# A change to a kernel

A Trainium2 kernel in raw Bass. Each change is traced through the code before it is run; then its result is given, and at the end why.

## The inputs

From the reference program:

~~~python
D_MODEL = 1024
BATCH = 1
SEQ = 256
DEPTH = 2
GDN_HEADS = 4
GDN_DK = 64
GDN_DV = 64
GDN_QK_W = GDN_HEADS * GDN_DK
GDN_V_W = GDN_HEADS * GDN_DV
GDN_QKV_W = 2 * GDN_QK_W + GDN_V_W
GDN_CONV = 4
GDN_CHUNK = 64
S5_WIDTH = 256
S5_GROUP_CH = 16
S5_GROUPS = S5_WIDTH // S5_GROUP_CH
S5_STATE = 64
DIFF_HEADS = 4
DIFF_DQK = 64
DIFF_DV = 2 * DIFF_DQK
DIFF_QK_W = DIFF_HEADS * 2 * DIFF_DQK
DIFF_V_W = DIFF_HEADS * DIFF_DV
Q_BLOCK = 128
MIX_WIDTH = GDN_V_W + S5_WIDTH + DIFF_V_W
IN_SIZES = (GDN_QKV_W, GDN_V_W, GDN_HEADS, GDN_HEADS, S5_WIDTH, DIFF_QK_W, DIFF_QK_W, DIFF_V_W)
IN_WIDTH = sum(IN_SIZES)
PEER_HEADS = 8
PEER_DQ = 128
PEER_DHALF = PEER_DQ // 2
N_KEYS = 128
N_EXPERTS = N_KEYS * N_KEYS
PEER_TOPK = 16
PEER_BLOCK = 128
NORM_EPS = 1e-6
kernel_name = "hybrid_gdn_s5_diffattn_peer"
~~~

The reference program's inputs, by name, type and shape:

~~~text
x: float32 [1, 256, 1024]
norm1_g: float32 [2, 1024]
w_in: float32 [2, 1024, 2824]
gdn_conv_w: float32 [2, 4, 768]
gdn_a_log: float32 [2, 4]
gdn_dt_bias: float32 [2, 4]
gdn_norm_g: float32 [2, 64]
s5_lambda_re: float32 [2, 16, 64]
s5_lambda_im: float32 [2, 16, 64]
s5_b_re: float32 [2, 16, 64, 16]
s5_b_im: float32 [2, 16, 64, 16]
s5_c_re: float32 [2, 16, 16, 64]
s5_c_im: float32 [2, 16, 16, 64]
s5_d: float32 [2, 256]
s5_log_step: float32 [2, 16]
s5_glu_w: float32 [2, 256, 512]
s5_glu_b: float32 [2, 512]
diff_lq1: float32 [2, 64]
diff_lk1: float32 [2, 64]
diff_lq2: float32 [2, 64]
diff_lk2: float32 [2, 64]
diff_norm_g: float32 [2, 128]
w_out: float32 [2, 1024, 1024]
norm2_g: float32 [2, 1024]
peer_wq: float32 [2, 1024, 1024]
peer_keys: float32 [2, 8, 2, 128, 64]
peer_u: float32 [2, 16384, 1024]
peer_v: float32 [2, 16384, 1024]
final_g: float32 [1024]
~~~

## The kernel

This version passes the check below. Parts that the changes do not touch are left out, as marked.

~~~python
from contextlib import ExitStack
import numpy as np
import concourse.bass as bass
from concourse import mybir
P = 128
D = 1024
KT = D // P
SEQ = 256
TB = SEQ // P
DEPTH = 2
HEADS = 4
DK = 64
CONV = 4
QKV = 3 * HEADS * DK
CT = QKV // P
GROUPS, GCH, NSTATE = 16, 16, 64
MT = GROUPS * NSTATE // P
# ... lines 18 to 41 left out
NI = DEPTH * TB
# ... lines 43 to 46 left out
def fields(*pairs):
    at, out = 0, {}
    for name, n in pairs:
        out[name] = (at, at + n)
        at += n
    return out, at
COLS, NCOLS = fields(("g1", KT), ("conv", CT * CONV), ("lre", MT), ("lim", MT), ("lst", MT), ("dsk", 2),
                     ("wab", KT * 8), ("bre", 2 * P), ("bim", 2 * P), ("cre", MT * 32), ("cim", MT * 32),
                     ("glu", 2 * 512))
HELD_COLS = COLS["cre"][0]
ROWS, NROWS = fields(("alog", HEADS), ("dt", HEADS), ("gng", DK), ("lq1", 64), ("lk1", 64), ("lq2", 64),
                     ("lk2", 64), ("dng", DV2), ("glb", 512), ("laminit", 1), ("lamrest", 1),
# ... lines 59 to 65 left out
        self.sem, self.per = sem, per
    def __call__(self, i, k):
        return self.sem, i * self.per + k
def place(i, slot):
    return slot if i != 1 else 2 + (slot - 32) * 117.0 / 88.0
class Stages:
    def __init__(self, *parts):
        self.parts = [[part, 0.0] for part in parts]
    def advance(self, limit):
        while self.parts:
            part = min(self.parts, key=lambda one: one[1])
            if part[1] > limit:
                return
            part[1] = next(part[0], END)
def build(nc, x, w_blocks, cols_d, rows_d, keys_d, u_tab, v_tab, cst_d, fin_d, out):
    with ExitStack() as ctx:
        _build(nc, ctx, x, w_blocks, cols_d, rows_d, keys_d, u_tab, v_tab, cst_d, fin_d, out)
def _build(nc, ctx, x, w_blocks, cols_d, rows_d, keys_d, u_tab, v_tab, cst_d, fin_d, out):
    def sb(name, shape, dt=F32):
        return ctx.enter_context(nc.sbuf_tensor(name, shape, dt))[(slice(None),) * len(shape)]
    def signal(name, per=1):
        return Signal(ctx.enter_context(nc.semaphore(name)), per)
    def bc(a, shape):
        return a.broadcast_to(shape)
    h = sb("h", [P, TB, D])
    hn = sb("hn", [P, D])
    hnT = sb("hnT", [P, KT, P])
    cst = sb("cst", [P, NCST])
    rows = sb("rows", [P, HELD_ROWS])
    cols = sb("cols", [P, HELD_COLS])
    keysT = sb("keysT", [P, PH, NKEY])
    scores = sb("scores", [P, PH, 2, NKEY])
    phase_c = sb("phase_c", [P, MT, P])
    phase_s = sb("phase_s", [P, MT, P])
    cz = sb("cz", [P, 3, MT, 32])
    raw = sb("raw", [P, CT, P + CONV - 1])
    keyT = sb("keyT", [P, 3, 2, P])
    zbuf = sb("zbuf", [P, 256])
    zg = sb("zg", [P, 256])
    vbuf = sb("vbuf", [P, TB, 512])
    kT = sb("kT", [P, HEADS, SEQ])
    uT = sb("uT", [P, 2, P])
    sbd = sb("sbd", [P, 2, P])
    gd = sb("gd", [P, 8 * 512])
# ... lines 110 to 116 stand in the diff
    def col(name):
        return cols[:, COLS[name][0]:COLS[name][1]]
    def row(name):
        return rows[:, ROWS[name][0]:ROWS[name][1]]
    def const(name):
        return cst[:, CST[name][0]:CST[name][1]]
    ident, tri, negT, negq, perm = const("ident"), const("tri"), const("negT"), const("negq"), const("perm")
    zeros, two0, qmask = const("zeros"), const("two0"), const("qmask")
    zq = cst[:, CST["zeros"][0]:CST["negq"][1]]
    lev = const("lev").rearrange("p (l i) -> p l i", l=LEVELS)
    iota = const("iota")
    def heads4(a):
        return a.rearrange("p (h i) -> p h i", h=HEADS)
    places = [gd[:, 512 * i:512 * i + 512] for i in range(8)]
    LT, QK, XM, ML0, ML1, TIT, dec, TI = (heads4(m) for m in places)
    ltqk = gd[:, 0:1024].rearrange("p (k h i) -> p k h i", k=2, h=HEADS)
    MLs = (ML0, ML1)
    convm = gd[:, 0:3072].rearrange("p (n i) -> p n i", n=CT * CONV)
    gbc = TI
    nat = raw.rearrange("p c t -> p (c t)")[:, 0:QKV]
    kb = hn[:, 0:256]
    qT = heads4(hn[:, 512:1024])
    qpT = gd[:, 1024:2048].rearrange("p (h t) -> p h t", h=PH)
    convd = keyT[:, :, :, :].rearrange("p k g t -> p (k g) t")
    s5b = [sa[:, 512 * i:512 * i + 512].rearrange("p (m r t) -> p m r t", m=2, r=2) for i in range(5)]
    s5y = sa[:, 2560:2816].rearrange("p (c t) -> p c t", c=2)
    s5w = sa[:, 2816:3072].rearrange("p (c t) -> p c t", c=2)
    gtmp = sa[:, 0:256]
    aos = sa[:, 0:512]
# ... lines 146 to 152 stand in the diff
    unew = zbuf
    def probs(t):
        return sa[:, 0:1024 * (t + 1)].rearrange("p (h m k) -> p h m k", h=HEADS, m=2)
    cand = sel[:, 0:512].rearrange("p (h a b) -> p h a b", h=2, a=TOPK)
    cand1 = sel[:, 0:512].rearrange("p (h n) -> p h n", h=2)
    scur2 = sel[:, 512:1024].rearrange("p (h a n) -> p h a n", h=2, a=2)
    cand2 = sel[:, 1024:1536].rearrange("p (h n) -> p h n", h=2)
    onehot = sel[:, 512:1536].rearrange("p (g k n) -> p g k n", g=4, k=TOPK)
    sm = [0]
# ... lines 162 to 168 stand in the diff
    pw = [(tiny(8), tiny(8)), (tiny(8), tiny(8))]
    carry = tiny(2 * MT).rearrange("p (r m) -> p r m", r=2)
    first = tiny(2 * MT).rearrange("p (r m) -> p r m", r=2)
    ab = tiny(8)
    tail = tiny(3 * CT).rearrange("p (c t) -> p c t", c=CT)
    beta, hbeta, gg, ga, gb_, ea, ngc, eg = (tiny(4) for _ in range(8))
    qkn, gss, dss = tiny(8), tiny(4), tiny(4)
    nlam, lsum = tiny(1), tiny(2)
    mx = tiny(8).rearrange("p (m h) -> p m h", m=2)
    zsum = tiny(8).rearrange("p (m h) -> p m h", m=2)
    rz = tiny(8).rearrange("p (m h) -> p m h", m=2)
    lrz = tiny(4)
    sv = tiny(64).rearrange("p (h a k) -> p h a k", h=2, a=2)
    si = tiny(64, U32).rearrange("p (h a k) -> p h a k", h=2, a=2)
    sif = tiny(64)
    tv = tiny(32).rearrange("p (h k) -> p h k", h=2)
    tp = tiny(32, U32).rearrange("p (h k) -> p h k", h=2)
    ab_u = tiny(64, U32)
    ab_f = tiny(64)
    eij = tiny(64)
    idf, idT = tiny(32), tiny(32)
    ids = [tiny(32, U32) for _ in range(2)]
    idv = [tiny(32, U32) for _ in range(3)]
    gate = tiny(32).rearrange("p (h k) -> p h k", h=2)
    gz, rgz = tiny(2), tiny(2)
# ... lines 194 to 199 stand in the diff
    xp = ps[:, 0:2, :].rearrange("p b n -> p (b n)")
    yp = ps[:, 2:4, :].rearrange("p b n -> p (b n)")
    hp = ps[:, 6:8, :].rearrange("p b n -> p (b n)")
# ... lines 203 to 209 stand in the diff
    v_in = [signal(f"v_in{s}") for s in range(VRING)]
    cst_ready = signal("cst_ready")
    sd_ready = signal("sd_ready", 2)
    rstd_ready = signal("rstd_ready")
    hn1_ready = signal("hn1_ready")
    hn2_ready = signal("hn2_ready")
    tr_done = signal("tr_done", 6)
    trT_ready = signal("trT_ready", 6)
    chunk_done = signal("chunk_done", NC)
    u_done = signal("u_done")
    fill_act = signal("fill_act", 6)
    convm_ready = signal("convm_ready")
    step_ready = signal("step_ready")
    half_angle = signal("half_angle")
    sines_ready = signal("sines_ready")
    tables_ready = signal("tables_ready")
    lam_sum = signal("lam_sum")
    lam_exp = signal("lam_exp")
# ... lines 228 to 237 left out
    y_done = signal("y_done", 4)
# ... lines 239 to 270 left out
    gout_done = signal("gout_done")
# ... lines 272 to 294 left out
    gelu_arg = signal("gelu_arg")
    gelu_tanh = signal("gelu_tanh")
    w_ready = signal("w_ready")
    v_used = signal("v_used")
    y_read = signal("y_read")
    pool_gate = signal("pool_gate")
    final_ss = signal("final_ss")
    final_ready = signal("final_ready")
    def rounds(i):
        return (3 * (i // 2),) if i % 2 == 0 else (3 * (i // 2) + 1, 3 * (i // 2) + 2)
    def round_heads(i, r):
        return (0, HEADS) if i % 2 == 0 else (2 * (r - 3 * (i // 2) - 1), 2)
    block = ctx.enter_context(nc.Block())
    @block.sync
# ... lines 309 to 319 stand in the diff
                sp.wait_ge(*sc_done(1, 2))
                params(1)
            for c, (name, half) in enumerate(CHUNKS):
                q = i * NC + c
                if q >= WRING:
                    sp.wait_ge(chunk_done.sem, q - WRING + 1)
                if name == "glu":
                    src = cols_d[i // TB, :, COLS["glu"][0]:COLS["glu"][1]]
                else:
                    src = w_blocks[(i // TB) * NB + BLOCKS.index(name), :, 1024 * half:1024 * half + 1024]
                sp.dma_start(wring[:, q % WRING, :, :].rearrange("p k c -> p (k c)"), src
                             ).then_inc(w_in[q % WRING].sem, 16)
# ... lines 332 to 337 stand in the diff
        sp.dma_start(g2, fin_d).then_inc(fin_in.sem, 16)
        sp.wait_ge(final_ready.sem, 1)
        sp.dma_start(out[0, 0:P, :], hn[:, :]).then_inc(out_done.sem, 16)
        sp.wait_ge(final_ready.sem, 2)
        sp.dma_start(out[0, P:2 * P, :], hnT[:, :, :].rearrange("p k t -> p (k t)")).then_inc(out_done.sem, 16)
        sp.wait_ge(out_done.sem, TB * 16)
    @block.tensor
    def _(pe):
        def mm(o, a, b, start=True):
            return nc.tensor.matmul(o, a, b, start=start, stop=True, skip_group_check=True)
        def turn(o, a):
            return nc.tensor.transpose(o, a, ident)
        def turn_mix(banks):
            for b, o in enumerate(banks):
# ... lines 352 to 370 left out
        def bu(i, j):
            r = slice(32 * j, 32 * j + 32)
            for m in range(2):
                for c, name in enumerate(("bre", "bim")):
                    ins = mm(M2[:, (2 * m + c) * P:(2 * m + c + 1) * P],
                             col(name).rearrange("p (c n) -> p c n", c=2)[r, m, :], uT[r, m, :])
            ins.then_inc(bu_done.sem, 1)
        def y_part(i, j):
            pe.wait_ge(*s5_ready(i, j + 1))
            A, B = s5b[3], s5b[4]
            for m in range(2):
                o = M2[32 * j:32 * j + 32, m * P:(m + 1) * P]
                mt = j + 4 * m
                mm(o, cz[:, 0, mt, :], A[:, m, 0, :])
                mm(o, cz[:, 1, mt, :], B[:, m, 1, :], False)
                mm(o, cz[:, 2, mt, :], A[:, m, 1, :], False)
                ins = mm(o, cz[:, 2, mt, :], B[:, m, 0, :], False)
            ins.then_inc(y_done.sem, 1)
# ... lines 389 to 401 left out
            for g in range(4):
                src = pr[:, g, 0, :] if i % 2 == 0 else pr[:, h0 + g // 2, 0, (g % 2) * P:(g % 2 + 1) * P]
                ins = turn(o[:, g * P:(g + 1) * P], src)
            ins.then_inc(pT_done.sem, 1)
        def mix(i):
            t, layer = i % 2, i // 2
            yield place(i, 36)
            pe.wait_ge(*hn1_ready(i, 1))
            if i > 0:
                pe.wait_ge(*sc_ready(i, 0))
            turn_mix((M0, M1))
            yield place(i, 38)
            pe.wait_ge(*trT_ready(i, 1))
            fill(i, "u", 0, M2, True)
# ... lines 416 to 422 stand in the diff
            for c in range(4):
                yield place(i, 40 + c)
                fill(i, f"qkv{c // 2}", c % 2, M0[:, 256 * (c // 2):256 * (c // 2) + 256], c == 0)
                if c == 1:
                    yield place(i, 41.5)
                    pe.wait_ge(*fill_act(i, 1))
                    bu(i, 0)
            yield place(i, 43.5)
            pe.wait_ge(*bu_ready(i, 1))
            bu(i, 1)
            for half in range(2):
                yield place(i, 44 + half)
                fill(i, "qkv2", half, M1[:, 0:256], True)
            yield place(i, 46)
# ... lines 437 to 526 left out
            if t == 1:
                yield place(i, 64)
                pe.wait_ge(*fill_act(i, 6))
                pe.wait_ge(sbd_ready.sem, layer + 1)
# ... lines 531 to 557 left out
            if t == 1:
                pe.wait_ge(inter_ready.sem, layer + 1)
# ... lines 560 to 568 left out
            ins.then_inc(gout_done.sem, 1)
            if t == 0:
                pe.wait_ge(kd_ready.sem, layer + 1)
# ... lines 572 to 576 left out
            if t == 0:
                pe.wait_ge(sbd_ready.sem, layer + 1)
# ... lines 579 to 614 left out
        def y_part_first(i):
            pe.wait_ge(*bu_ready(i, 2))
            if i % 2 == 0:
                pe.wait_ge(tables_ready.sem, i // 2 + 1)
# ... lines 619 to 626 left out
        def attention(i):
            t = i % 2
            rs = rounds(i)
            yield place(i, 66.8)
            pe.wait_ge(*yT_ready(i, 1))
            mm(M2, two0, row("glb"))
            w = chunk_in(i, "glu", 0)
            for k in range(2):
                ins = mm(M2, s5w[:, k, :], w[:, 2 * k:2 * k + 2, :].rearrange("p k c -> p (k c)"), False)
            ins.then_inc(chunk_done.sem, 1)
            yield place(i, 69)
            pe.wait_ge(*glu_out(i, 1))
            pe.wait_ge(*fill_act(i, 6))
            if t == 1:
                pe.wait_ge(inter_ready.sem, i // 2 + 1)
            scores_of(i, rs[0], *round_heads(i, rs[0]))
            if t == 1:
                yield place(i, 71.3)
                pe.wait_ge(att_exp.sem, rs[0] + 1)
                scores_of(i, rs[1], *round_heads(i, rs[1]))
                yield place(i, 74.3)
                pe.wait_ge(att_exp.sem, rs[1] + 1)
                turn_probs(i, rs[0], *round_heads(i, rs[0]), M3)
            yield place(i, 76.3)
            turn_probs(i, rs[-1], *round_heads(i, rs[-1]), M2)
            yield place(i, 78.2)
            pe.wait_ge(pT_ready.sem, rs[-1] + 1)
            for hd in range(HEADS):
                for kb_ in range(t + 1):
                    ins = mm(M3[:, hd * P:(hd + 1) * P], pT[:, hd * (t + 1) + kb_, :],
                             vbuf[:, kb_, hd * P:(hd + 1) * P], kb_ == 0)
            ins.then_inc(ao_done.sem, 1)
# ... lines 659 to 675 left out
        stages = Stages(mix(0), attention(0))
        stages.advance(END - 1)
        for n in range(NP + 1):
            if n % 4 == 0 and n < NP:
                b = n // 4
                stages = Stages(mix(b + 1), attention(b + 1)) if b + 1 < NI else Stages()
# ... lines 682 to 684 left out
                for half in range(2):
                    ins = mm(bank(half), perm, hn[:, 512 * half:512 * half + 512])
                ins.then_inc(xp_ready.sem, 1)
            for j in range(PAIR):
                if n > 0 and j % 4 == 3:
                    values(n - 1, j // 4)
                stages.advance(PAIR * (n % 4) + j)
            if n % 4 == 3:
                stages.advance(END - 1)
    @block.vector
    def _(dve):
        V = nc.vector
        fence = V.drain
        def add_y(b):
# ... lines 699 to 714 stand in the diff
            V.tensor_scalar(kk_, th, float(1.0 / (2.0 * np.pi)), magic, ALU.mult, ALU.add)
            fence()
            V.tensor_scalar(zz, xr, 1.0 / 128.0, None, ALU.mult)
            V.tensor_scalar(kk_, kk_, magic, None, ALU.subtract)
            fence()
            turn_parts = (6.28125, 0.0019340515136718750, 2.0 * np.pi - 6.28125 - 0.0019340515136718750)
            V.tensor_scalar(em1, zz, 1.0 / 9.0, 1.0, ALU.mult, ALU.add)
            for part in turn_parts:
                V.scalar_tensor_tensor(th, kk_, -float(part), th, ALU.mult, ALU.add)
                fence()
            V.tensor_scalar(th, th, -float(np.float32(3.1415925)), float(np.float32(3.1415925)), ALU.max, ALU.min)
            fence()
            V.scalar_tensor_tensor(c2, th, -1.0, th, ALU.mult, ALU.max)
            V.tensor_scalar(s2, th, 0.5, None, ALU.mult)
            fence()
            V.tensor_scalar(c2, c2, -0.5, float(np.float32(np.pi / 2)), ALU.mult, ALU.add).then_inc(half_angle.sem, 1)
            yield 6
            for n in range(8, 0, -1):
                V.tensor_tensor(em1, em1, zz, ALU.mult)
                fence()
                if n > 1:
                    V.tensor_scalar(em1, em1, 1.0 / n, 1.0, ALU.mult, ALU.add)
                    fence()
            yield 8
            for _ in range(7):
                V.scalar_tensor_tensor(em1, em1, 2.0, em1, ALU.add, ALU.mult)
                fence()
            V.tensor_scalar(mag, em1, 1.0, None, ALU.add)
            dve.wait_ge(sines_ready.sem, layer + 1)
# ... lines 744 to 751 stand in the diff
            V.tensor_tensor(t2, t2, t1, ALU.add)
            V.tensor_tensor(aim, mag, sin1, ALU.mult)
            fence()
            V.tensor_tensor(are, em1, pw[0][0], ALU.mult)
            V.reciprocal(t2, t2)
# ... lines 757 to 766 stand in the diff
            fence()
            V.tensor_tensor(kre, kre, t2, ALU.mult)
# ... lines 769 to 785 stand in the diff
                V.tensor_tensor(t0, pc, pc, ALU.mult)
                V.tensor_tensor(t1, psn, psn, ALU.mult)
                V.scalar_tensor_tensor(ns_, pc, 2.0, psn, ALU.mult, ALU.mult)
                fence()
                V.tensor_tensor(phase_c[:, :, n:2 * n], A, B, ALU.subtract)
                V.tensor_tensor(nc_, t0, t1, ALU.subtract)
                fence()
                V.tensor_tensor(A, phase_c[:, :, 0:n], psb, ALU.mult)
                V.tensor_tensor(B, phase_s[:, :, 0:n], pcb, ALU.mult)
                fence()
                V.tensor_tensor(phase_s[:, :, n:2 * n], A, B, ALU.add)
# ... lines 797 to 805 stand in the diff
            V.tensor_tensor(B2, cim, krb, ALU.mult)
            fence()
            V.tensor_tensor(cz[:, 0], A, B, ALU.subtract)
            V.tensor_tensor(cz[:, 1], B, A, ALU.subtract)
            V.scalar_tensor_tensor(cz[:, 2], A2, -1.0, B2, ALU.mult, ALU.subtract)
            V.drain().then_inc(tables_ready.sem, 1)
        def ssm(i, j):
            t = i % 2
            bub, R, A, B = s5b[j % 2], s5b[2], s5b[3], s5b[4]
            ph_c = bc(phase_c[:, j:MT:4, :][:, :, None, :], [P, 2, 2, P])
            ph_s = bc(phase_s[:, j:MT:4, :][:, :, None, :], [P, 2, 2, P])
            if t == 1 and j == 0:
                V.tensor_tensor(first[:, 0, :], carry[:, 0, :], pw[1][0], ALU.mult)
                V.tensor_tensor(first[:, 1, :], carry[:, 0, :], pw[1][1], ALU.mult)
                V.tensor_tensor(t0, carry[:, 1, :], pw[1][1], ALU.mult)
                V.tensor_tensor(t1, carry[:, 1, :], pw[1][0], ALU.mult)
                fence()
                V.tensor_tensor(first[:, 0, :], first[:, 0, :], t0, ALU.subtract)
                V.tensor_tensor(first[:, 1, :], first[:, 1, :], t1, ALU.add)
            dve.wait_ge(*bu_ready(i, j + 1))
            if j > 0:
                dve.wait_ge(*y_done(i, j))
            V.tensor_tensor(A, bub, ph_c, ALU.mult)
            V.tensor_tensor(B, bub, ph_s, ALU.mult)
            fence()
            V.tensor_tensor(R[:, :, 0, :], A[:, :, 0, :], B[:, :, 1, :], ALU.add)
            V.tensor_tensor(R[:, :, 1, :], A[:, :, 1, :], B[:, :, 0, :], ALU.subtract)
# ... lines 833 to 841 left out
            if t == 0:
                V.tensor_copy(carry[:, :, j:MT:4].rearrange("p r m -> p m r"), bub[:, :, :, P - 1])
            V.tensor_tensor(A, bub, ph_c, ALU.mult)
            V.tensor_tensor(B, bub, ph_s, ALU.mult)
# ... lines 846 to 854 left out
        def att_scales(i, r, h0, nh):
# ... lines 856 to 858 left out
            V.tensor_scalar(lrz[:, h0:h0 + nh], rz[:, 1, h0:h0 + nh], nlam, None, ALU.mult)
# ... lines 860 to 863 left out
            for hd in range(h0, h0 + nh):
                V.scalar_tensor_tensor(pr[:, hd, 0, :], pr[:, hd, 0, :], rz[:, 0, hd:hd + 1], pr[:, hd, 1, :],
                                       ALU.mult, ALU.add)
            V.drain().then_inc(pd_ready.sem, 1)
        def heads64(a):
            return a.rearrange("p (h d) -> p h d", d=DK)
        def norm1(i):
            dve.wait_ge(*sd_ready(i, 1))
            V.reciprocal(rstd, rstd).then_inc(rstd_ready.sem, 1)
        def mix(i):
            t, layer = i % 2, i // 2
            rs = rounds(i)
            if i == 0:
                yield place(i, 1)
# ... lines 878 to 885 stand in the diff
            if i > 0:
                yield place(i, 34)
                norm1(i)
            yield place(i, 42)
            dve.wait_ge(*fill_act(i, 1))
            V.tensor_tensor(ga, ab[:, 0:4], row("dt"), ALU.add)
            fence()
            V.scalar_tensor_tensor(gb_, ga, -1.0, ga, ALU.mult, ALU.max)
            V.tensor_scalar(ga, ga, 0.0, None, ALU.max)
            V.drain().then_inc(a_pre.sem, 1)
            yield place(i, 44.3)
            dve.wait_ge(*a_ln(i, 1))
            V.tensor_tensor(ga, ga, gb_, ALU.add)
            V.tensor_scalar(hbeta, beta, 0.25, 0.25, ALU.mult, ALU.add)
# ... lines 900 to 918 left out
            for k in ssm(i, 2):
                yield place(i, 54 + k)
                if k < 2:
# ... lines 922 to 924 left out
                    V.scalar_tensor_tensor(heads64(zg), heads64(zg), 0.5, bc(row("gng")[:, None, :], [P, HEADS, DK]),
# ... lines 926 to 960 left out
            if t == 0:
                dve.wait_ge(state_done.sem, layer + 1)
# ... lines 963 to 981 left out
        def attention(i):
            t, layer = i % 2, i // 2
# ... lines 984 to 986 left out
            for half in range(2):
                V.scalar_tensor_tensor(s5y[:, half, :], uT[:, half, :], col("dsk")[:, half:half + 1], s5y[:, half, :],
# ... lines 989 to 994 left out
            if t == 1:
                yield place(i, 65.6)
                dve.wait_ge(inter_done.sem, layer + 1)
# ... lines 998 to 1001 left out
                V.tensor_tensor(nat[:, 512:768], nat[:, 512:768], inter0, ALU.subtract)
# ... lines 1003 to 1019 left out
                att_max_of(i, rs[1], *round_heads(i, rs[1]))
            yield place(i, 72.8)
            att_diff(i, rs[0], *round_heads(i, rs[0]))
            if t == 1:
                yield place(i, 73.8)
                att_scales(i, rs[1], *round_heads(i, rs[1]))
                yield place(i, 75.2)
                att_diff(i, rs[1], *round_heads(i, rs[1]))
            yield place(i, 80)
            dve.wait_ge(*ao_ss(i, 1))
            V.reciprocal(dss, dss).then_inc(dss_ready.sem, 1)
            yield place(i, 81.9)
            dve.wait_ge(*ao_scaled(i, 1))
            V.scalar_tensor_tensor(heads4(hn[:, 512:1024]), heads4(aos), row("lamrest"),
                                   bc(row("dng")[:, None, :], [P, HEADS, P]), ALU.mult, ALU.mult)
# ... lines 1035 to 1040 stand in the diff
            V.scalar_tensor_tensor(c, c, 1.0, o[:, 0:(hi - lo) * P].rearrange("p (c t) -> p c t", t=P), ALU.add,
                                   ALU.mult).then_inc(silu_ready.sem, 1)
        def top(n):
            b, lo, layer = n // 4, 2 * (n % 4), n // 8
            S = scores[:, lo:lo + 2, :, :]
            both = [(hd, a) for hd in range(2) for a in range(2)]
            yield
            dve.wait_ge(*sc_ready(b, 1 if lo < 4 else 2))
            for hd, a in both:
                V.max(sv[:, hd, a, 0:8], S[:, hd, a, :])
            yield
            fence()
            for hd, a in both:
                V.max_index(si[:, hd, a, 0:8], sv[:, hd, a, 0:8], S[:, hd, a, :])
            yield
# ... lines 1056 to 1086 left out
            V.tensor_tensor(gate, tv, bc(tv[:, :, 0:1], [P, 2, TOPK]), ALU.subtract).then_inc(top_ready.sem, 1)
# ... lines 1088 to 1110 left out
            off = float(layer * NEXP)
# ... lines 1112 to 1166 left out
        for value, what in ((EPS, eps), (4e-6 * DK, eps_q), (4e-6, eps_k)):
            V.memset(what, value)
        for m in range(2):
            V.memset(wmat[:, m, :], 0.0)
        V.memset(sbd[:, :, :], 0.0)
        dve.wait_ge(cst_in.sem, 16)
        V.tensor_copy(perm.rearrange("p (q i c) -> p q i c", q=4, i=8),
                      ident.rearrange("p (c i q) -> p q i c", c=4, i=8))
        V.tensor_scalar(two0, bc(ident[:, 0:1], [P, P]), 2.0, None, ALU.mult)
        V.tensor_reduce(qmask, ident.rearrange("p (q s) -> p q s", q=4), AX, ALU.add)
        V.tensor_scalar(const("lev"), const("lev"), -1.0, None, ALU.mult)
        V.drain().then_inc(cst_ready.sem, 1)
        stages = Stages(mix(0), attention(0))
        stages.advance(END - 1)
        for n in range(NP):
# ... lines 1182 to 1187 stand in the diff
                dot(n, j)
                if j == 0 and n > 0:
                    weights(n - 1)
                if 2 <= j < 23 and (2 * j) % 3 != 1:
                    next(choose, None)
                if j == 26 and n % 4 != 3:
                    gates(n + 1)
                if j == PAIR - 1:
                    gelu(n)
                stages.advance(PAIR * (n % 4) + j)
            if n % 4 == 3:
                stages.advance(END - 1)
        weights(NP - 1)
        for _ in final(1, hnT[:, :, :].rearrange("p k t -> p (k t)")):
            pass
    @block.scalar
    def _(act):
        S = nc.scalar
        def copy(dst, src, scale=1.0):
            return S.activation(dst, src, ACT.Copy, scale=scale)
        def turned(i, n, o, hn_tiles):
            act.wait_ge(*tr_done(i, n))
            copy(hnT[:, hn_tiles, :], o.rearrange("p (k t) -> p k t", k=4)).then_inc(trT_ready.sem, 1)
        def bu_copy(i, j):
            act.wait_ge(*bu_done(i, j + 1))
            if j >= 2:
                act.wait_ge(*s5_ready(i, j - 1))
            copy(s5b[j % 2], M2.rearrange("p (m r t) -> p m r t", m=2, r=2)).then_inc(bu_ready.sem, 1)
        def y_copy(i, j):
# ... lines 1217 to 1229 stand in the diff
        def att_exps(i, r, h0, nh):
            pr = probs(i % 2)
            nk = (i % 2 + 1) * P
            act.wait_ge(att_max.sem, r + 1)
            for m, o in enumerate((M2, M3)):
                for j in range(nh):
                    hd = h0 + j
                    S.activation(pr[:, hd, m, :], o[:, j * nk:(j + 1) * nk], ACT.Exp, bias=mx[:, m, hd:hd + 1],
                                 scale=DK ** -0.5, accum_out=zsum[:, m, hd:hd + 1])
            S.drain().then_inc(att_exp.sem, 1)
        def att_second(i, r, h0, nh):
            pr = probs(i % 2)
            act.wait_ge(att_rz.sem, r + 1)
            for hd in range(h0, h0 + nh):
# ... lines 1244 to 1251 left out
                s = slice(hd * width, (hd + 1) * width)
                copy(dst[:, s], src[:, s], scales[:, hd:hd + 1])
        def squares_of(dst, src, n, width, out_):
            for hd in range(n):
                at = slice(hd * width, (hd + 1) * width)
                S.activation(out_[:, at], src[:, at], ACT.Square,
                             accum_out=dst[:, hd:hd + 1])
        def norm_square(t, dst):
            S.activation(dst, h[:, t, :], ACT.Square, scale=1.0 / 32.0, accum_out=ss)
            S.drain()
            return S.activation(rstd, ss, ACT.Sqrt, bias=eps)
        def mix(i):
            t, layer = i % 2, i // 2
            rs = rounds(i)
# ... lines 1266 to 1275 stand in the diff
            if i >= TB:
                act.wait_ge(y_read.sem, i - 1)
            if i > 0:
# ... lines 1279 to 1302 stand in the diff
                    ins = copy(convm[:, n, :], ident, col("conv")[:, n:n + 1])
            S.drain().then_inc(convm_ready.sem, 1)
            yield place(i, 42.6)
            bu_copy(i, 0)
            yield place(i, 43)
            act.wait_ge(*a_pre(i, 1))
            S.activation(beta, ab[:, 4:8], ACT.Tanh, scale=0.5)
            S.activation(gb_, gb_, ACT.Exp, scale=-1.0)
            S.activation(ea, row("alog"), ACT.Exp)
            S.drain()
            S.activation(gb_, gb_, ACT.Ln, bias=1.0)
            S.drain().then_inc(a_ln.sem, 1)
            yield place(i, 44.2)
            act.wait_ge(*chunk_done(i, AT["qkv1", 1] + 1))
# ... lines 1317 to 1329 left out
            for hd in range(HEADS):
                S.activation(dec[:, hd, :], M3[:, hd * P:(hd + 1) * P], ACT.Exp,
                             bias=ngc[:, hd:hd + 1])
            S.activation(eg, ngc, ACT.Exp, scale=-1.0)
# ... lines 1334 to 1406 left out
            act.wait_ge(*gout_done(i, 1))
# ... lines 1408 to 1410 left out
            if t == 0:
                yield place(i, 86.5)
                act.wait_ge(state_done.sem, layer + 1)
# ... lines 1414 to 1439 left out
        def attention(i):
            t = i % 2
            rs = rounds(i)
            yield place(i, 65.8)
            act.wait_ge(*y_arg(i, 1))
            S.activation(s5w, s5w, ACT.Tanh, scale=GELU).then_inc(y_tanh.sem, 1)
            yield place(i, 67.3)
            act.wait_ge(*chunk_done(i, AT["glu", 0] + 1))
            S.activation(gtmp, M2[:, 256:512], ACT.Tanh, scale=0.25).then_inc(glu_tanh.sem, 1)
            yield place(i, 70.3)
            att_exps(i, rs[0], *round_heads(i, rs[0]))
            yield place(i, 71.8)
            att_second(i, rs[0], *round_heads(i, rs[0]))
            if t == 1:
                yield place(i, 72.7)
                att_exps(i, rs[1], *round_heads(i, rs[1]))
                yield place(i, 74.3)
                att_second(i, rs[1], *round_heads(i, rs[1]))
                yield place(i, 75)
                att_copy(i, rs[0], False, M3)
            yield place(i, 77)
            att_copy(i, rs[-1], True, M2)
            yield place(i, 79)
            act.wait_ge(*ao_done(i, 1))
            squares_of(dss, M3, HEADS, P, squares)
            S.drain()
            S.activation(dss, dss, ACT.Sqrt, scale=1.0 / DV2, bias=eps).then_inc(ao_ss.sem, 1)
            yield place(i, 81)
# ... lines 1468 to 1473 stand in the diff
                S.activation(gate[:, hd, :], gate[:, hd, :], ACT.Exp, accum_out=gz[:, hd:hd + 1])
            S.drain().then_inc(gexp_ready.sem, 1)
        def final(t):
            act.wait_ge(y_read.sem, 3 + t)
            norm_square(t, junk).then_inc(final_ss.sem, 1)
        def final_first():
            yield 33.5
            final(0)
        act.wait_ge(cst_in.sem, 16)
        act.wait_ge(cst_ready.sem, 1)
        stages = Stages(mix(0), attention(0))
        stages.advance(END - 1)
        for n in range(NP):
# ... lines 1487 to 1492 stand in the diff
                if j == PAIR - 1:
                    act.wait_ge(gelu_arg.sem, n + 1)
                    S.activation(gt, gt, ACT.Tanh, scale=GELU).then_inc(gelu_tanh.sem, 1)
                stages.advance(PAIR * (n % 4) + j)
            if n % 4 == 3:
                stages.advance(END - 1)
        final(1)
    @block.gpsimd
    def _(pool):
        def gather(dst, table, index, done):
            nc.gpsimd.indirect_dma_start(dst, None, table, bass.IndirectOffsetOnAxis(ap=index, axis=0)
                                         ).then_inc(done.sem, 16)
        for n in range(NP + 1):
            if n < NP:
# ... lines 1507 to 1521 left out
def kernel(**inputs):
# ... lines 1523 to 1532 left out
    def states(v):
        return v.reshape(L, MT, P).transpose(0, 2, 1)
# ... lines 1535 to 1538 left out
    put(cols, COLS, "g1", a["norm1_g"].reshape(L, KT, P).transpose(0, 2, 1))
    put(cols, COLS, "conv", a["gdn_conv_w"].reshape(L, CONV, CT, P).transpose(0, 3, 2, 1))
    put(cols, COLS, "lre", states(a["s5_lambda_re"]))
    put(cols, COLS, "lim", states(a["s5_lambda_im"]))
    put(cols, COLS, "lst", states(np.repeat(a["s5_log_step"][:, :, None], NSTATE, 2)))
    put(cols, COLS, "dsk", a["s5_d"].reshape(L, 2, P).transpose(0, 2, 1))
    put(cols, COLS, "wab", w_in[..., 1024:1032])
    for name, key in (("bre", "s5_b_re"), ("bim", "s5_b_im")):
# ... lines 1547 to 1551 left out
        put(cols, COLS, name, b.transpose(0, 2, 1, 3))
    for name, key in (("cre", "s5_c_re"), ("cim", "s5_c_im")):
        c = np.zeros((L, P, MT, 32), np.float32)
# ... lines 1555 to 1557 left out
        put(cols, COLS, name, c)
    put(cols, COLS, "glu", a["s5_glu_w"].reshape(L, 2, P, 512).transpose(0, 2, 1, 3))
# ... lines 1560 to 1565 left out
    put(rows, ROWS, "laminit", lam_init)
# ... lines 1567 to 1589 left out
~~~

## The check

Each version is built for the chip and then run in the instruction-level simulator with its race detector on. The run must end, and the outputs must be finite and agree with the reference within bounds. A version can fail by a data race, a semaphore race, a deadlock, NaN or inf, wrong values, a read of memory that it has not written, or a refusal by the build. The simulator fills memory that was never written with NaN and refuses most reads of bytes that still belong to an earlier tile.

## Change 1, to the kernel above

~~~diff
--- before.py
+++ after.py
@@ -110,7 +110,7 @@
     sa = sb("sa", [P, 3072])
     sel = sb("sel", [P, 1536])
     wmat = sb("wmat", [P, 2, 1056])
-    small = sb("small", [P, 1376])
+    small = sb("small", [P, 1408])
     uring = sb("uring", [P, URING, D])
     vring = sb("vring", [P, VRING, D])
     wring = sb("wring", [P, WRING, 4, BLK])
@@ -146,7 +146,10 @@
     squares = sa[:, 512:1024]
     pT = sa[:, 2048:3072].rearrange("p (g q) -> p g q", g=8)
     g2 = sa[:, 2048:3072]
-    c_out = sa[:, 1024:1536].rearrange("p (r m c) -> p r m c", r=2, m=MT)
+    def s5_outs(layer):
+        return sa[:, 1024:1536] if layer == 0 else gd[:, 2048:2560]
+    def s5_room(layer):
+        return sa[:, 1536:2560] if layer == 0 else gd[:, 3072:4096]
     junk = sa[:, 0:D]
     kd = kb
     inter0, inter1 = kb, uT[:, :, :].rearrange("p c t -> p (c t)")
@@ -162,7 +165,7 @@
     def tiny(n, dt=F32):
         a = sm[0]
         sm[0] += n
-        assert sm[0] <= 1376, sm[0]
+        assert sm[0] <= 1408, sm[0]
         return small[:, a:a + n] if dt == F32 else small[:, a:a + n].bitcast(dt)
     ss, rstd, eps, eps_q, eps_k = (tiny(1) for _ in range(5))
     (stp, xr, th, zz, em1, kk_, s2, c2, t0, t1, t2, sin1, cosm1, are, aim, kre, kim, mag) = (tiny(8) for _ in range(18))
@@ -194,6 +197,8 @@
     gh = [tiny(32) for _ in range(2)]
     dots, ge, gt, dh, pk, pkT = (tiny(32) for _ in range(6))
     jk = tiny(64)
+    poles = tiny(3 * MT)
+    lre, lim, lst = (poles[:, MT * k:MT * k + MT] for k in range(3))
     ps = ctx.enter_context(nc.psum_tensor("ps", [P, 8, 512], F32))
     def bank(i):
         return ps[:, i, :]
@@ -203,7 +208,8 @@
     M0, M1, M2, M3 = (bank(4 + i) for i in range(4))
     x_in = [signal(f"x_in{t}") for t in range(TB)]
     cst_in, fin_in, out_done = signal("cst_in"), signal("fin_in"), signal("out_done")
-    params_in = signal("params_in", 64)
+    params_in = signal("params_in", 48)
+    s5_in = signal("s5_in", 32)
     g2_in = signal("g2_in", 16)
     w_in = [signal(f"w_in{s}") for s in range(WRING)]
     u_in = [signal(f"u_in{s}") for s in range(URING)]
@@ -309,11 +315,15 @@
     def _(sp):
         def params(layer):
             sp.dma_start(cols[:, :], cols_d[layer, :, 0:HELD_COLS]).then_inc(params_in.sem, 16)
-            sp.dma_start(sa[:, 1024:1536], cols_d[layer, :, HELD_COLS:HELD_COLS + 512]).then_inc(params_in.sem, 16)
             sp.dma_start(rows[:, :], rows_d[layer, :, 0:HELD_ROWS]).then_inc(params_in.sem, 16)
             sp.dma_start(keysT[:, :, :].rearrange("p h n -> p (h n)"), keys_d[layer, :, :]).then_inc(params_in.sem, 16)
+        def s5_params(layer):
+            at = COLS["lre"][0]
+            sp.dma_start(poles, cols_d[layer, :, at:at + 3 * MT]).then_inc(s5_in.sem, 16)
+            sp.dma_start(s5_outs(layer), cols_d[layer, :, HELD_COLS:HELD_COLS + 512]).then_inc(s5_in.sem, 16)
         sp.dma_start(h[:, 0, :], x[0, 0:P, :]).then_inc(x_in[0].sem, 16)
         sp.dma_start(cst[:, 0:CST["perm"][0]], cst_d[:, 0:CST["perm"][0]]).then_inc(cst_in.sem, 16)
+        s5_params(0)
         params(0)
         for i in range(NI):
             if i == TB:
@@ -332,6 +342,9 @@
                 if (name, half) == ("out3", 1):
                     sp.wait_ge(*ao_done(i, 1))
                     sp.dma_start(g2, rows_d[i // TB, :, HELD_ROWS:NROWS]).then_inc(g2_in.sem, 16)
+                    if i == TB - 1:
+                        sp.wait_ge(*gout_done(i, 1))
+                        s5_params(1)
                 if q == 2 * WRING:
                     sp.dma_start(h[:, 1, :], x[0, P:2 * P, :]).then_inc(x_in[1].sem, 16)
         sp.wait_ge(hn2_ready.sem, NI)
@@ -416,7 +429,7 @@
             yield place(i, 39)
             pe.wait_ge(*trT_ready(i, 2))
             fill(i, "u", 1, M2, True)
-            pe.wait_ge(*params_in(layer, 64))
+            pe.wait_ge(*params_in(layer, 48))
             for k in range(KT):
                 ins = mm(M2[:, 256:264], hnT[:, k, :], col("wab").rearrange("p (k c) -> p k c", k=KT)[:, k, :], k == 0)
             ins.then_inc(u_done.sem, 1)
@@ -699,16 +712,25 @@
             t = b % 2
             dve.wait_ge(v_used.sem, 128 * (b + 1))
             V.tensor_tensor(h[:, t, :], h[:, t, :], yp, ALU.add).then_inc(y_read.sem, 1)
-        def tables(i):
-            layer = i // 2
-            dve.wait_ge(*params_in(layer, 64))
+        def lambdas(layer):
+            dve.wait_ge(*params_in(layer, 48))
             V.tensor_tensor_reduce(jk, row("lq1"), row("lk1"), 1.0, 0.0, ALU.mult, ALU.add, lsum[:, 0:1])
             fence()
             V.tensor_tensor_reduce(jk, row("lq2"), row("lk2"), 1.0, 0.0, ALU.mult, ALU.add, lsum[:, 1:2])
             V.drain().then_inc(lam_sum.sem, 1)
+        def lambda_difference(layer):
+            dve.wait_ge(lam_exp.sem, layer + 1)
+            V.tensor_tensor(nlam, lsum[:, 1:2], lsum[:, 0:1], ALU.subtract)
+            fence()
+            V.tensor_tensor(nlam, nlam, row("laminit"), ALU.subtract)
+        def tables(layer):
+            if layer > 0:
+                dve.wait_ge(*gout_done(TB - 1, 1))
+                dve.wait_ge(*y_done(TB - 1, 4))
+            dve.wait_ge(*s5_in(layer, 32))
             dve.wait_ge(step_ready.sem, layer + 1)
-            V.tensor_tensor(xr, col("lre"), stp, ALU.mult)
-            V.tensor_tensor(th, col("lim"), stp, ALU.mult)
+            V.tensor_tensor(xr, lre, stp, ALU.mult)
+            V.tensor_tensor(th, lim, stp, ALU.mult)
             fence()
             V.tensor_scalar(xr, xr, -80.0, 80.0, ALU.max, ALU.min)
             magic = 12582912.0
@@ -744,8 +766,8 @@
             V.scalar_tensor_tensor(sin1, s2, 2.0, c2, ALU.mult, ALU.mult)
             V.scalar_tensor_tensor(cosm1, s2, -2.0, s2, ALU.mult, ALU.mult)
             yield 10
-            V.tensor_tensor(t2, col("lre"), col("lre"), ALU.mult)
-            V.tensor_tensor(t1, col("lim"), col("lim"), ALU.mult)
+            V.tensor_tensor(t2, lre, lre, ALU.mult)
+            V.tensor_tensor(t1, lim, lim, ALU.mult)
             fence()
             V.tensor_scalar(pw[0][0], cosm1, 1.0, None, ALU.add)
             V.tensor_copy(pw[0][1], sin1)
@@ -757,10 +779,10 @@
             fence()
             V.tensor_tensor(are, are, cosm1, ALU.add)
             fence()
-            V.tensor_tensor(kre, are, col("lre"), ALU.mult)
-            V.tensor_tensor(t0, aim, col("lim"), ALU.mult)
-            V.tensor_tensor(kim, aim, col("lre"), ALU.mult)
-            V.tensor_tensor(t1, are, col("lim"), ALU.mult)
+            V.tensor_tensor(kre, are, lre, ALU.mult)
+            V.tensor_tensor(t0, aim, lim, ALU.mult)
+            V.tensor_tensor(kim, aim, lre, ALU.mult)
+            V.tensor_tensor(t1, are, lim, ALU.mult)
             fence()
             V.tensor_tensor(kre, kre, t0, ALU.add)
             V.tensor_tensor(kim, kim, t1, ALU.subtract)
@@ -769,17 +791,14 @@
             V.tensor_tensor(kim, kim, t2, ALU.mult)
             V.memset(phase_c[:, :, 0:1], 1.0)
             V.memset(phase_s[:, :, 0:1], 0.0)
-            dve.wait_ge(lam_exp.sem, layer + 1)
-            V.tensor_tensor(nlam, lsum[:, 1:2], lsum[:, 0:1], ALU.subtract)
-            fence()
-            V.tensor_tensor(nlam, nlam, row("laminit"), ALU.subtract)
+            room = s5_room(layer)
             n = 1
             while n < P:
                 yield 12 + 2 * n.bit_length()
                 pc, psn = pw[0] if n in (1, 4, 16, 64) else pw[1]
                 nc_, ns_ = pw[1] if n in (1, 4, 16, 64) else pw[0]
-                A = sa[:, 1536:2048].rearrange("p (m t) -> p m t", m=MT)[:, :, 0:n]
-                B = sa[:, 2048:2560].rearrange("p (m t) -> p m t", m=MT)[:, :, 0:n]
+                A = room[:, 0:512].rearrange("p (m t) -> p m t", m=MT)[:, :, 0:n]
+                B = room[:, 512:1024].rearrange("p (m t) -> p m t", m=MT)[:, :, 0:n]
                 pcb, psb = bc(pc[:, :, None], [P, MT, n]), bc(psn[:, :, None], [P, MT, n])
                 V.tensor_tensor(A, phase_c[:, :, 0:n], pcb, ALU.mult)
                 V.tensor_tensor(B, phase_s[:, :, 0:n], psb, ALU.mult)
@@ -797,9 +816,10 @@
                 fence()
                 n *= 2
             yield 28
+            c_out = s5_outs(layer).rearrange("p (r m c) -> p r m c", r=2, m=MT)
             cre, cim = c_out[:, 0], c_out[:, 1]
             krb, kib = bc(kre[:, :, None], [P, MT, 32]), bc(kim[:, :, None], [P, MT, 32])
-            A, B, A2, B2 = (sa[:, 1536 + k * 256:1792 + k * 256].rearrange("p (m c) -> p m c", m=MT) for k in range(4))
+            A, B, A2, B2 = (room[:, k * 256:k * 256 + 256].rearrange("p (m c) -> p m c", m=MT) for k in range(4))
             V.tensor_tensor(A, cre, krb, ALU.mult)
             V.tensor_tensor(B, cim, kib, ALU.mult)
             V.tensor_tensor(A2, cre, kib, ALU.mult)
@@ -878,8 +898,13 @@
                 norm1(i)
             if t == 0:
                 yield place(i, 2)
-                for k in tables(i):
+                lambdas(layer)
+            if i == 0:
+                for k in tables(layer):
                     yield place(i, k)
+            if t == 0:
+                yield place(i, 29)
+                lambda_difference(layer)
             if i >= TB:
                 yield place(i, 32.5)
                 add_y(i - TB)
@@ -1035,6 +1060,10 @@
         def level_mask(i, lv):
             dve.wait_ge(*x_done(i, lv - 2))
             V.tensor_tensor(MLs[lv % 2], LT, bc(lev[:, lv:lv + 1, :], [P, HEADS, P]), ALU.mult).then_inc(ml_ready.sem, 1)
+        def next_tables():
+            yield 76
+            for k in tables(1):
+                yield 74 + 1.2 * k
         def silu(i, lo, hi, o):
             dve.wait_ge(*conv_tanh(i, 1 if lo == 0 else 2))
             c = convd[:, lo:hi, :]
@@ -1182,6 +1211,8 @@
             if n % 4 == 0:
                 b = n // 4
                 stages = Stages(mix(b + 1), attention(b + 1)) if b + 1 < NI else Stages(final_first())
+                if b == 0:
+                    stages = Stages(mix(1), attention(1), next_tables())
             choose = top(n + 1) if n % 4 != 3 else iter(())
             next(choose, None)
             for j in range(PAIR):
@@ -1217,13 +1248,14 @@
             act.wait_ge(*y_done(i, j + 1))
             r = slice(32 * j, 32 * j + 32)
             copy(s5y[r, :, :], M2[r, 0:256].rearrange("p (c t) -> p c t", c=2)).then_inc(y_ready.sem, 1)
-        def tables_exp(i):
-            act.wait_ge(*params_in(i // 2, 64))
-            S.activation(stp, col("lst"), ACT.Exp).then_inc(step_ready.sem, 1)
-        def tables_sin(i):
-            act.wait_ge(lam_sum.sem, i // 2 + 1)
+        def tables_exp(layer):
+            act.wait_ge(*s5_in(layer, 32))
+            S.activation(stp, lst, ACT.Exp).then_inc(step_ready.sem, 1)
+        def lambdas(layer):
+            act.wait_ge(lam_sum.sem, layer + 1)
             S.activation(lsum, lsum, ACT.Exp).then_inc(lam_exp.sem, 1)
-            act.wait_ge(half_angle.sem, i // 2 + 1)
+        def tables_sin(layer):
+            act.wait_ge(half_angle.sem, layer + 1)
             S.activation(s2, s2, ACT.Sin)
             S.activation(c2, c2, ACT.Sin)
             S.drain().then_inc(sines_ready.sem, 1)
@@ -1266,10 +1298,8 @@
             if i == 0:
                 act.wait_ge(x_in[0].sem, 16)
             elif t == 0:
-                yield place(i, 1)
-                tables_exp(i)
                 yield place(i, 5)
-                tables_sin(i)
+                lambdas(layer)
             yield place(i, 33.5)
             if i == 1:
                 act.wait_ge(x_in[1].sem, 16)
@@ -1279,24 +1309,27 @@
                 act.wait_ge(xp_ready.sem, i)
             norm_square(t, hn[:, :]).then_inc(sd_ready.sem, 1)
             if i == 0:
-                tables_exp(i)
+                tables_exp(layer)
             yield place(i, 35)
             act.wait_ge(*rstd_ready(i, 1))
             copy(hn[:, :], h[:, t, :], rstd).then_inc(hn1_ready.sem, 1)
             yield place(i, 37)
-            act.wait_ge(*params_in(layer, 64))
+            act.wait_ge(*params_in(layer, 48))
             for b, o in enumerate((M0, M1)):
                 act.wait_ge(*tr_done(i, b + 1))
                 for k in range(4):
                     copy(hnT[:, 4 * b + k, :], o[:, k * P:(k + 1) * P], col("g1")[:, 4 * b + k:4 * b + k + 1])
                 S.drain().then_inc(trT_ready.sem, 1)
             if i == 0:
-                tables_sin(i)
+                lambdas(layer)
+                tables_sin(layer)
             yield place(i, 40)
             act.wait_ge(*u_done(i, 1))
             copy(uT[:, :, :], M2[:, 0:256].rearrange("p (c t) -> p c t", c=2))
             copy(ab, M2[:, 256:264])
             S.drain().then_inc(fill_act.sem, 1)
+            if t == 0 and layer > 0:
+                act.wait_ge(tables_ready.sem, layer + 1)
             for part in range(3):
                 yield place(i, 41 + 0.6 * part)
                 for n in range(8 * part, 8 * part + 8):
@@ -1468,6 +1501,11 @@
             act.wait_ge(*dss_ready(i, 1))
             heads(aos, M3, dss, P)
             S.drain().then_inc(ao_scaled.sem, 1)
+        def next_tables():
+            yield 75
+            tables_exp(1)
+            yield 81
+            tables_sin(1)
         def softmax(n):
             act.wait_ge(top_ready.sem, n + 1)
             for hd in range(2):
@@ -1487,6 +1525,8 @@
             if n % 4 == 0:
                 b = n // 4
                 stages = Stages(mix(b + 1), attention(b + 1)) if b + 1 < NI else Stages(final_first())
+                if b == 0:
+                    stages = Stages(mix(1), attention(1), next_tables())
             for j in range(PAIR):
                 if j == 24 and n % 4 != 3:
                     softmax(n + 1)
~~~

### Trace

1. The diff in order.
   - `small` and its assert go from 1376 to 1408.
   - `c_out` becomes `s5_outs`: `sa[1024:1536]` for layer 0, `gd[2048:2560]` for layer 1. `s5_room` is `sa[1536:2560]` or `gd[3072:4096]`.
   - `poles` (24 columns) holds `lre`, `lim`, `lst`.
   - `params_in` is 48 per layer; `s5_in` is new at 32.
   - SP gains `s5_params(0)` at the start and `s5_params(1)` at chunk `("out3", 1)` of i=1. The PE wait becomes 48.
   - DVE `tables` loses the lambda parts, gains waits, and takes a layer. `mix` calls `tables` only for i=0, and `next_tables` runs `tables(1)` beside block 1.
   - ACT `tables_exp`, `lambdas` and `tables_sin` are split, with a `next_tables` and a `tables_ready` wait before `convm`.

2. Space and operands. `poles` is 3*8 = 24 columns, and a sum that fitted 1376 reaches at most 1400, under 1408. SBUF growth is 128 bytes per partition, and the total cannot be formed from the printed lines. `COLS` puts `lre`, `lim`, `lst` next to each other, so `at:at + 3 * MT` copies 24 matching columns. The `c_out` view covers 2*8*32 = 512 columns. `room` gives A and B 512 columns each, or four pieces of 256. All are F32 SBUF, legal for VectorE and ScalarE.

3. Counts. `params` now issues three DMAs, so 48 per layer. The waits are `params_in(0, 48)` = 48 and `params_in(1, 48)` = 96, and all four users were changed. `s5_params` issues two: waits of 32 and 64. Could a layer 1 increment satisfy a layer 0 wait? Layer 1 issues only after `gout_done(1, 1)` = 2. Block 1's PE work lies behind `tables_ready`, hence behind the layer 0 `s5_in` waits. The thresholds are full totals of what has been issued, which is what the Trainium skill's DMA page demands, since a partial value says nothing about landed bytes.

4. Is `poles` overwritten while layer 0 reads it? ACT reads `lst` before `step_ready`, DVE reads `lre` and `lim` before `tables_ready`, and PE waits for `tables_ready` in `y_part_first`. SP's wait for `gout_done(1, 1)` is behind all of them.

5. `s5_params(1)` writes `gd[2048:2560]`, which is place 4, ML1, and also part of `convm`. Printed users in block 1 are ACT writing `convm` and DVE writing ML1 in `level_mask`; PE reads both. Each write is consumed by a PE matmul ahead of the gated output. The TensorE page says matmuls complete in program order, so the increment on the gout matmul covers earlier reads. `qpT` is `gd[1024:2048]`, used later for queries, and ends where the DMA begins. The gout body and the inversion lines are left out; the printed names show no later use.

6. `room` for layer 1 is `gd[3072:4096]`, places 6 and 7: `dec` and `TI`/`gbc`. DVE waits for `gout_done(TB - 1, 1)` = 2 before writing. `dec` is written by ACT for the decay products, and TI feeds PE, both upstream of gout. The closing condition is the same PE completion.

7. Other targets of `tables(1)`: `cz` is read by PE in `y_part`. `y_done` has 4 per block, so `y_done(1, 4)` = 8, exactly the last increment of block 1. `phase_c`, `phase_s` and `pw` are read by `ssm(1, j)` on DVE. The `ssm` stages near 54 map to `place(1, 54)` = 2 + 22*1.3295 = 31.2, and `next_tables` starts at 76, so they are issued earlier. `t0` and `t1` are used by `ssm` only at j=0. Block 2 reads the tables after `next_tables` has been exhausted by `stages.advance(END - 1)` at n=3.

8. Block 2 reuses `gd` with ACT writing `convm` in `gd[0:3072]`, over the layer 1 C matrices at 2048:2560. The added line `act.wait_ge(tables_ready.sem, layer + 1)` waits for 2 before the first part. `V.drain().then_inc(tables_ready.sem, 1)` follows every read of `c_out`. PE reads `convm` after ACT, and DVE's own places follow in its queue. A wait that closes this hazard is present.

9. Can the two engines block each other in block 1? ACT at 75 waits `s5_in` 64 and signals `step_ready`. DVE at 76 waits both, runs until `yield 6`, and has signalled `half_angle` by then; resumption is at 74 + 7.2 = 81.2. ACT at 81 waits `half_angle` 2 and signals `sines_ready`. DVE needs that after `yield 8`, at 83.6. Neither needs the other's later work. `softmax` at j=24 of n=2 is slot 88 and `gelu` is slot 95, both afterwards.

10. Does SP reach `s5_params(1)` while ACT sits at 75? SP needs `chunk_done` for q - WRING, then `ao_done(1, 1)`, then `gout_done` 2. PE issues attention output at `place(1, 78.2)` = 63.4. ACT's aos copy is at `place(1, 81)` = 67.1, DVE's scaling at `place(1, 81.9)` = 68.3. The output projection's turn and copy stages are in left-out lines; slot 75 on ACT corresponds to about 86.9 in block 1's scale, so stages up to there have issued. The value of WRING and the exact out slots are not printed. If the chunk that SP needs were consumed only after an ACT step beyond 75, the queues would lock. The printed slots do not show this. PE in n=2 needs weights of n-1=1, given before ACT enters n=2.

11. Lambda path. For i=0 DVE `lambdas(0)` signals `lam_sum`; ACT runs `lambdas(0)` then `tables_sin(0)`. DVE reaches `half_angle` without needing `lam_exp`, so no cycle. `lambda_difference(0)` at 29 waits `lam_exp` 1. For i=2, DVE at 2, ACT at 5, DVE at 29: values 2 and 2. `nlam` is first used in `att_scales` far later and its last block 1 read was issued earlier on DVE. The rows of layer 1 are guarded by `params_in` 96 inside `lambdas`.

12. Removed ordering. Block 2 ACT no longer waits for `half_angle` early; it still waits `y_read` 1 before `norm_square`, and 96 before reading `g1`. Layer 1 tables no longer use `sa`, so no new writer meets `g2`, `aos` or `s5b` there. In layer 0 the `sa` ranges are unchanged.

13. Weighing. The riskiest access is the reuse of `gd[2048:4096]` between blocks 1 and 2. The front is closed by `gout_done` 2 on SP and DVE, the back by the `tables_ready` wait on ACT. The remaining doubt is the unseen out slots against ACT's wait at 75. The forecast is that the version passes.

Verdict before the run: it passes the check (chance of passing: 80 in 100).

### Result

The version failed with a data race.

~~~text
RaceCondition: Single-core race (core 0)
READ(phase_c) without proper synchronization with prior op WRITE(phase_c) which is DVE instruction #72, but this READ is only synchronized with DVE instructions through #69.
Prior Instruction I-4561 : DVE Memset out=[dt.float32@phase_c_set:[[1024, 128], [128, 8]]] mode=Const constant=1065353216 
Current Instruction I-4563 : DVE TensorTensor out=[dt.float32@sa_set+1536:[[3072, 128], [64, 8]]] in=[dt.float32@phase_c_set:[[1024, 128], [128, 8]], dt.float32@small_set+149:[[1408, 128], [1, 8]]] op=AluOpType.mult 
~~~

## Trying a fix

The message names DVE #72, I-4561, the memset of `phase_c[:, :, 0:1]`, and its reader I-4563, the first `V.tensor_tensor(A, phase_c[:, :, 0:n], pcb, ALU.mult)`. Output `sa+1536` is layer 0's `room`, count 1 means n=1, and `small+149` is `pw[0][0]` (5 + 18*8). Only I-4562, presumably the `phase_s` memset, lies between. DVE sync reaches #69, before the memsets. The old body had `fence()` between its two `nlam` subtracts there; moving them to `lambda_difference` took that drain away. The next multiply reads `phase_s` after its memset with the same gap, and layer 1 shares the body. A repair must synchronize both memsets before the loop's first reads, by a wait or an explicit drain. Once before the loop suffices, as every iteration ends in `fence()`. The moved lambda helpers keep their own drains.

~~~diff
--- before.py
+++ after.py
@@ -792,4 +792,5 @@
             V.memset(phase_c[:, :, 0:1], 1.0)
             V.memset(phase_s[:, :, 0:1], 0.0)
+            fence()
             room = s5_room(layer)
             n = 1
~~~

The added drain completes both memsets, and the `kre` and `kim` products, before the first reads of `phase_c` and `phase_s`, in both layers. It changes no semaphore count and no space, and waits on no other engine, so it brings no new deadlock. What remains is a fault hidden behind this early stop: the reuse of `gd` after `gout_done`, and SP's chunk order against ACT's wait at slot 75. Those rest partly on left-out lines, so some doubt stays. Chance of passing: 85 in 100.

The patched version passed the check.

The run confirms the gap between the memsets and the loop's first reads, and no fault showed behind it. The patched version was not run on a chip. The new `fence()` cures the fault and gives up no part of the change. It also drains the `kre` and `kim` products, which the loop does not read. Moving both memsets above the `fence()` before those products would serve too, untested.

## Why change 1 failed

A VectorE read needs a synchronization after the VectorE write it depends on, and queue order is not one. The check's message applies that rule. Before the change, a drain meant for `nlam` protected these lines by position alone.

The Trainium skill's VectorE page reports stale same-engine reads, but one intervening DVE operation removed them. The `phase_s` memset intervenes before the first read, so harm on a chip is unclear.

The trace in hindsight. Step 12, "Removed ordering", was the place for this fault. It discussed `half_angle`, `y_read` and `sa`, but never listed the `fence()` inside the deleted `nlam` lines. Step 1 wrote only that `tables` "loses the lambda parts", and step 11 followed where the lambda work went, not what its old place had been protecting.

Step 7 visited `phase_c` only against the readers in `ssm`, not against its own first read inside `tables`. Steps 5, 6 and 8 looked at cross-engine reuse of `gd`, and the patched version passed with that reuse unchanged. Step 13 accordingly ranked the wrong access as riskiest. The last sentence of step 10 is also wrong: `weights(n - 1)` for n=2 is issued by DVE at j=0 of its own n=2 iteration, and nothing printed makes ACT wait for it before entering n=2. This had no part in the failure.

To carry over. When a block is moved out of a VectorE sequence, list every `fence()` and every wait that leaves with it and check the writes before the gap against the reads after it, including buffers that the moved block never names.
